# A change to a kernel

A Trainium2 kernel in raw Bass. Each change is traced through the code before it is run; then its result is given, and at the end why.

## The inputs

From the reference program:

~~~python
D_MODEL = 1024
BATCH = 1
SEQ = 512
DEPTH = 1
N_META = 16
GRID_W = 64
Q_BLOCK = 128
HEAD_DIM = 64
ROPE_THETA = 10000.0
EPS = 1e-6
A_HEADS = 8
A_KV_HEADS = 2
A_GROUP = A_HEADS // A_KV_HEADS
A_WIDTH = A_HEADS * HEAD_DIM
A_KV_WIDTH = A_KV_HEADS * HEAD_DIM
B_HEADS = 4
B_VDIM = 2 * HEAD_DIM
B_WIDTH = B_HEADS * B_VDIM
MIX_WIDTH = A_WIDTH + B_WIDTH
IN_WIDTH = A_WIDTH + 2 * A_KV_WIDTH + 3 * B_WIDTH
D_FF = -(-8 * D_MODEL // (3 * 256)) * 256
MLA_HEADS = 8
MLA_Q_RANK = 384
MLA_KV_RANK = 256
MLA_NOPE_DIM = 64
MLA_ROPE_DIM = 32
MLA_V_DIM = 64
MLA_QK_DIM = MLA_NOPE_DIM + MLA_ROPE_DIM
FOX_HEADS = 8
FOX_HEAD_DIM = 64
FOX_WIDTH = FOX_HEADS * FOX_HEAD_DIM
MIX_WIDTH_2 = MLA_HEADS * MLA_V_DIM + FOX_WIDTH
BLOCK_Q = 128
IN_SPLITS = (MLA_Q_RANK, MLA_KV_RANK, MLA_ROPE_DIM, FOX_WIDTH, FOX_WIDTH, FOX_WIDTH, FOX_HEADS)
IN_WIDTH_2 = sum(IN_SPLITS)
PEER_HEADS = 8
N_KEYS = 128
N_EXPERTS = N_KEYS * N_KEYS
PEER_QDIM = 256
PEER_HALF = PEER_QDIM // 2
def setup_inputs(seed=0):
    out = dict(first_inputs(seed))
    for name, value in second_inputs(seed + 1).items():
        if name != "x":
            out[name + "_2"] = value
    return out
def setup_inputs(seed=0):
    import zlib
    import numpy as np
    out = dict(_drawn_inputs(seed))
    spreads = {}
    factors = {'a_q_norm_g': 8.0,
     'a_k_norm_g': 8.0,
     'b_lambda_k1': 8.0,
     'b_lambda_q2': 8.0,
     'b_ada_2': 7.54,
     'norm1_g_2': 8.0,
     'mla_qa_g_2': 8.0,
     'mla_kva_g_2': 8.0,
     'w_uq_2': 2.899,
     'mla_q_g_2': 8.0,
     'mla_k_g_2': 8.0,
     'fox_q_g_2': 8.0,
     'fox_k_g_2': 8.0,
     'norm2_g_2': 8.0}
    for name, (base, spread) in spreads.items():
        noise = np.random.default_rng([zlib.crc32(name.encode()), seed]).standard_normal(out[name].shape)
        drawn = base * np.exp(spread * noise) if base else spread * noise
        out[name] = __import__('jax').numpy.asarray(drawn.astype(out[name].dtype))
    for name, factor in factors.items():
        out[name] = (out[name] * factor).astype(out[name].dtype)
    return out
~~~

## The kernel

This version passes the check below. Parts that the changes do not touch are left out, as marked.

~~~python
from contextlib import ExitStack
import numpy as np
import concourse.bass as bass
from concourse import mybir
ALU = mybir.AluOpType
ACT = mybir.ActivationFunctionType
F32 = mybir.dt.float32
F32R = mybir.dt.float32r
I32 = mybir.dt.int32
U32 = mybir.dt.uint32
AX = mybir.AxisListType
P = 128
D = 1024
KD = D // P
# ... lines 15 to 21 left out
HD = 64
# ... lines 23 to 29 left out
PH, TOPK, NKEYS = 8, 16, 128
SLOTS = PH * TOPK
DT = T - 1
DN = DT * P
# ... lines 34 to 41 stand in the diff
FIRST_ROW, LAST_ROW = 4, NE - AHEAD
LOW = -3.0e38
MASK = -(2.0 ** 100)
CH = 2048
# ... lines 46 to 53 left out
WR = 6
C_G1, C_GF, C_N1, C_N2, C_BADA, C_QA, C_KVA, NCOL = 0, 8, 16, 24, 32, 80, 83, 85
K_ID, K_TRIU, K_MASK, K_ONES, K_IOTA, K_FREQ, NCONST = 0, 128, 256, 384, 512, 528, 544
# ... lines 57 to 64 left out
def build(nc, wst, wada, x_in, meta_in, cols_in, rowsa_in, rowsb_in, rope_in, const_in, pos_in,
          subk_in, peer_u, peer_v, out):
    ctx = ExitStack()
    with ctx:
        def sb(name, shape, dt=F32):
            return ctx.enter_context(nc.sbuf_tensor(name, shape, dt))
        def sem(name):
            return ctx.enter_context(nc.semaphore(name))
        def cut(arena, at, *dims):
            n = int(np.prod(dims))
            v = arena[:, at:at + n]
            if len(dims) == 2:
                return v.rearrange("p (a b) -> p a b", a=dims[0])
            if len(dims) == 3:
                return v.rearrange("p (a b c) -> p a b c", a=dims[0], b=dims[1])
            return v
        def over(ap, n):
            return ap.unsqueeze(len(ap.shape)).broadcast_to([*ap.shape, n])
        def each(ap, n):
            return ap.unsqueeze(1).broadcast_to([ap.shape[0], n, *ap.shape[1:]])
        ps = ctx.enter_context(nc.psum_tensor("ps", [P, 8, 512], F32))
        x = sb("x", [P, T, D])
        big_at = -(-nc.sbuf_base // 32) * 32
        big = sb("big", [P, WR * CH + 4224])
        r2 = sb("r2", [P, 17312])
        r2_at = big_at + 4 * (WR * CH + 4224)
        assert nc.sbuf_base == r2_at + 4 * 17312
        r1 = sb("r1", [P, 11360])
# ... lines 93 to 104 left out
        ident = const[:, K_ID:K_ID + P]
# ... lines 106 to 110 left out
        ring = cut(big, 0, WR, CH)
        hT = cut(big, WR * CH, KD, KEYS)
        qz = cut(r1, 0, 16, 512)
        kTa = cut(r1, 8192, 2, KEYS)
        kTb = cut(r1, 8192 + 2 * KEYS, 4, KEYS)
# ... lines 116 to 136 left out
        aT = cut(r1, 0, NF, 512)
        sg = cut(r2, 7168, 2, 512)
        xn1 = cut(r1, 4096, 2, D)
# ... lines 140 to 162 left out
        kT_mla = cut(r1, 0, 8, 512)
        kT_fox = cut(r1, 4096, 8, 512)
        v_fox = cut(r1, 8192, T, 512)
# ... lines 166 to 169 left out
        qktok = [[cut(r2, at, 8, MLA_QK), cut(r2, at + 768, 8, MLA_QK)] for at in (12960, 14496)]
# ... lines 171 to 175 left out
        latn = cut(big, WR * CH, 640)
        latT = cut(big, WR * CH + 640, 2, 5 * P)
        msq = cut(big, WR * CH + 1920, 2, 8, MLA_QK)
        rp = cut(big, WR * CH + 3456, 4, 8, 16)
        pair_r = cut(halves("pair_r", big_at + 4 * (WR * CH + 3968), 2 * P), 0, 2, P)
        prob2 = cut(big, WR * CH, 4, 512)
        probT2 = cut(big, WR * CH + 2048, 2, 512)
        trig = cut(r1, 10240, 5, T * 16)
        fst = cut(r1, 10560, 3, 16, 4)
        mst = cut(r1, 10752, 3, T, 16)
        logf = cut(r1, 10944, 3, 32)
        fcum = cut(r1, 11040, 2, T, 8)
        lst = cut(r1, 11104, 3, 8)
        sst2 = sst
        qpT = cut(r1, 0, 4, 512)
        subk = cut(r1, 2048, 16, P)
# ... lines 192 to 195 left out
        gtmp = cut(r1, 10240, 2, 256)
        keys = cut(r1, 10720, NKEYS)
# ... lines 198 to 200 left out
        uraw = cut(r2, 9216, UR, D)
        uT_hi = cut(halves("uT_hi", r2_at + 4 * (9216 + UR * D), D), 0, 2, KD // 2, P)
        uT_lo = cut(halves("uT_lo", r2_at + 4 * (10240 + UR * D), D), 0, 2, KD // 2, P)
        x_flat = x.rearrange("p t d -> p (t d)")
        act_ring = ([x_flat[:, DN * s:DN * s + DN] for s in range(INX)]
                    + [r2[:, DN * (AHEAD - 1 - s):DN * (AHEAD - s)] for s in range(INX, AHEAD)])
        topv = cut(r2, 14336, 2, TOPK)
        spare = cut(r2, 14368, 2, P)
        cand = cut(r2, 14624, 2, NCAND)
        bestv = cut(r2, 14896, TOPK)
        topi = cut(r2, 14912, T, 2 * SLOTS).bitcast(U32)
# ... lines 212 to 220 stand in the diff
        rank_bits = cut(r2, 14368, 2, SLOTS).bitcast(U32)
        ranks = cut(r2, 14624, 2, SLOTS)
# ... lines 223 to 229 stand in the diff
        v_hi = cut(halves("v_hi", big_at + 4 * 5632, 2 * D), 0, 2, D)
        vraw = cut(r1, 0, VR, D)
        v_lo = cut(halves("v_lo", r1_at, VR * D), 0, VR, D)
        urows = [cut(big, 8192 + D * i, D) for i in range(RW)]
        vrows = [cut(big, 8192 + D * (RW + i), D) for i in range(RW)]
        yacc = cut(big, 8192 + 2 * RW * D, 2, D)
        hot3 = cut(r1, 3072, TOPK, 16)
        ranks3 = cut(r1, 3328, 2, TOPK)
        bits3 = cut(r1, 3360, 2, TOPK).bitcast(U32)
        topf3 = cut(r1, 3392, 2, TOPK)
        wrap3 = cut(r1, 3424, TOPK)
        e3 = cut(r1, 3440, 2, TOPK)
        expf = cut(r1, 3472, TOPK)
        idx = cut(r1, 3488, SLOTS).bitcast(U32)
        dots = cut(r1, 3616, SLOTS)
# ... lines 245 to 251 stand in the diff
        w_load = [sem(f"w_load{i}") for i in range(WR)]
        w_used = sem("w_used")
        setup_pool, setup_dve, rope_ready = sem("setup_pool"), sem("setup_dve"), sem("rope_ready")
        ln_rms, ln_xn, ln_tr, ln_hT = sem("ln_rms"), sem("ln_xn"), sem("ln_tr"), sem("ln_hT")
# ... lines 256 to 281 left out
            sem(n) for n in ("s2_ready", "max2", "exp2", "pt2", "pt2_done", "av2", "o2_done"))
        h2_tr, h2_ev, qp_acc, qp_ev, sk_acc, sk_ev = (
            sem(n) for n in ("h2_tr", "h2_ev", "qp_acc", "qp_ev", "sk_acc", "sk_ev"))
# ... lines 285 to 291 stand in the diff
        keys_acc, u_tr, u_hi_done, u_lo_done, v_hi_done, v_lo_done = (
            sem(n) for n in ("keys_acc", "u_tr", "u_hi_done", "u_lo_done", "v_hi_done", "v_lo_done"))
        a_acc, a_ready, w_done, ew_hi_done, ew_lo_done, v_acc = (
            sem(n) for n in ("a_acc", "a_ready", "w_done", "ew_hi_done", "ew_lo_done", "v_acc"))
# ... lines 296 to 300 left out
        ranks_ready, hot_ready = sem("ranks_ready"), sem("hot_ready")
# ... lines 302 to 304 left out
        def chunk(eng, c):
            eng.wait_ge(w_load[c % WR], 16 * (c // WR + 1))
# ... lines 307 to 336 left out
        def rows_at(i):
            return [n for n in range(len(rows3)) if row_step(n) == i]
        dots_step = [row_step(rows3.index((0, 16 * h + 15))) for h in range(PH)]
# ... lines 340 to 349 stand in the diff
        @block.sync
        def _(sp):
            for t in range(T):
                sp.dma_start(x[:, t, :], x_in[t]).then_inc(x_in_s[t], 16)
            for c in range(WR):
                sp.dma_start(ring[:, c, :], wst[c]).then_inc(w_load[c], 16)
            whole = (NCHUNK - WR) // WR
            with sp.Fori(0, whole) as i:
                for c in range(WR):
                    sp.wait_ge(w_used, i * WR + (c + 1))
                    sp.dma_start(ring[:, c, :], wst[bass.ds(i * WR + (WR + c), 1), :, :].rearrange("a p n -> p (a n)")
                                 ).then_inc(w_load[c], 16)
            for c in range(WR * (whole + 1), NCHUNK):
                sp.wait_ge(w_used, c - WR + 1)
                sp.dma_start(ring[:, c % WR, :], wst[c]).then_inc(w_load[c % WR], 16)
            def load_u(j):
                if j >= UR:
                    sp.wait_ge(u_tr, 2 * (j - UR) + 2)
                sp.dma_start(uraw[:, j % UR, :], u_by_key[:, j, :]).then_inc(u_load[j % UR], 16)
            def load_v(i):
                if i >= VR:
                    sp.wait_ge(v_acc, i - VR + 1)
# ... lines 372 to 399 stand in the diff
                load_u(j)
            for i in range(NE):
                if i + AHEAD + UR < NE:
                    load_u(i + AHEAD + UR)
                if i + VR < NE:
                    load_v(i + VR)
                if i % GB == GB - 1 and i // GB + 2 < NE // GB:
                    load_gates(i // GB + 2)
                if i == LAST_ROW + 4:
                    sp.wait_ge(u_row, SLOTS)
                    sp.wait_ge(v_row, SLOTS)
                    sp.wait_ge(x_out, 16 * T)
                    for t in range(T):
                        sp.dma_start(xback[t], xd[t]).then_inc(x_back, 16)
            sp.wait_ge(y_ready, 1)
            sp.dma_start(out[DT], xback[DT]).then_inc(y_out, 16)
            for t in range(DT):
                sp.wait_ge(y_ready, t + 2)
                sp.dma_start(out[t], xback[t]).then_inc(y_out, 16)
            sp.wait_ge(y_out, 16 * T)
        @block.gpsimd
        def _(pool):
# ... lines 422 to 454 left out
            def slot_keys(t):
                pool.wait_ge(ranks_ready, t + 1)
                for a in range(2 if t else 1):
                    hk = hot[:, a].rearrange("p (h k) r -> p h k r", h=PH)
                    mk = pool.tensor_tensor(hk, hk, each_pick(a), ALU.mult)
                mk.then_inc(hot_ready, 1)
            slot_keys(0)
            for t in range(DT):
                pool.wait_ge(slot_ready, t + 1)
                for c in range(NCH):
# ... lines 465 to 476 stand in the diff
                    pool.wait_ge(idx_ready, n // TOPK + 1)
                if n >= RW:
                    pool.wait_ge(done, n - RW + 1)
# ... lines 480 to 482 left out
        def _(act):
# ... lines 484 to 491 left out
            def norm(layer, tiles, junk):
                for t in tiles:
# ... lines 494 to 504 left out
                    src = xmeta[0:n, :] if t == T else x[:, t, :]
                    act.activation(junk[0:n, t % 2, :], src, ACT.Square, scale=1 / 32, bias=zero[0:n, :],
# ... lines 507 to 517 left out
            def pj_evac(j):
# ... lines 519 to 524 left out
                if n in (0, 1, 3, 4):
                    h = 4 * n if n < 2 else 8 + 4 * (n - 3)
                    act.activation(qz[0:64, h:h + 4:2, s:s + P], b[0:64], ACT.Copy)
                    act.activation(qz[64:P, h + 1:h + 4:2, s:s + P], b[64:P], ACT.Copy).then_inc(pj_ev, 1)
                elif n == 2:
                    act.activation(kTa[:, :, s:s + r], b[:, :, 0:r], ACT.Copy).then_inc(pj_ev, 1)
                else:
                    act.activation(kTb[:, 2 * (n - 5):2 * (n - 5) + 2, s:s + r], b[:, :, 0:r],
                                   ACT.Copy).then_inc(pj_ev, 1)
            for j, (n, t) in enumerate(pj_jobs):
# ... lines 535 to 537 left out
                if n < 7:
# ... lines 539 to 544 left out
                    if n == 2:
                        act.activation(va[0:r, t, :], b[:, P:256], ACT.Copy)
                    act.activation(raw[0:r, j % 3, 0:w], b[:, 0:w], ACT.Copy)
                else:
                    act.activation(vb[0:r, t, (n - 7) * 256:(n - 6) * 256], b, ACT.Copy)
# ... lines 550 to 556 left out
            def high_part(c):
# ... lines 558 to 560 left out
                act.activation(high_of(c), ring[:, c % WR, :], ACT.Copy).then_inc(w_hi_done, 1)
# ... lines 562 to 569 left out
            def prob_evac(p):
# ... lines 571 to 573 left out
                act.activation(probT[:, p % 2, 0:512], ps[:, 4 + p % 2, :], ACT.Copy).then_inc(pta_done, 1)
# ... lines 575 to 585 left out
            def mix_and_norm(first, layer, junk):
                for t in range(T + 1):
                    if t < T:
                        act.wait_ge(mixt_tr, first + t + 1)
                        act.activation(h_hi[:, :, t * P:(t + 1) * P],
                                       ps[:, 0:2, :].rearrange("p a (b n) -> p (a b) n", n=P),
                                       ACT.Copy).then_inc(mixt_ev, 1)
# ... lines 593 to 599 left out
            def high_act(g):
                if g >= 2:
                    act.wait_ge(w_used, W_DOWN + g - 1)
                act.activation(a_hi[:, g % 2], aT[:, 2 * g:2 * g + 2, :], ACT.Copy).then_inc(a_hi_done, 1)
# ... lines 604 to 607 left out
            for f in range(NF):
# ... lines 609 to 615 left out
                for g in range(2):
                    if f == gate_at[g] + 1:
                        act.wait_ge(gate_acc, g + 1)
                        act.activation(gates[:, g, :].rearrange("p (a b) -> p a b", a=2),
                                       ps[:, 4 + 2 * g:6 + 2 * g, :], ACT.Copy).then_inc(gate_ev, 1)
# ... lines 621 to 631 left out
            def fx_evac(k):
# ... lines 633 to 636 left out
                act.activation(dst[:, h:h + 4, t * P:(t + 1) * P],
                               ps[:, k % 4, :].rearrange("p (a n) -> p a n", a=4), ACT.Copy).then_inc(fx_ev, 1)
            def latent_squares(t):
                for i, (at, n) in enumerate(((0, QR), (QR, KVR))):
                    act.drain()
                    act.activation(lat_junk[:, 0:n], lat[:, t, at:at + n], ACT.Square, scale=n ** -0.5, bias=zero[:],
# ... lines 643 to 646 left out
            for j in range(9 * T):
# ... lines 648 to 653 left out
                if n < 3:
                    first = 256 * ((n + 2) % 3)
                    w = min(256, LAT - first)
                    act.activation(lat[:, t, first:first + w], b[:, 0:w], ACT.Copy)
                elif n < 7:
# ... lines 659 to 663 left out
                    act.activation(fraw[:, k % 2, :], b, ACT.Copy)
                else:
                    act.activation(v_fox[:, t, 256 * (n - 7):256 * (n - 6)], b, ACT.Copy)
# ... lines 667 to 682 left out
            act.activation(pair_r[:, 0, :], ident, ACT.Copy)
            act.activation(pair_r[:, 1, :], maskt, ACT.Copy)
            def latent_evac(t):
                for g in range(4):
                    dst = qT_mla if g < 2 else kT_mla
                    act.wait_ge(mq_tr, 4 * t + g + 1)
                    act.activation(dst[0:MLA_QK, 4 * (g % 2):4 * (g % 2) + 4, t * P:(t + 1) * P],
                                   ps[0:MLA_QK, 6 + g % 2, :].rearrange("p (a n) -> p a n", a=4),
                                   ACT.Copy).then_inc(mq_ev, 1)
            for t in range(T):
# ... lines 693 to 702 left out
                act.activation(qtok, ps[:, 2:4, 0:384].rearrange("p a (b n) -> p a b n", n=MLA_QK), ACT.Copy)
                kv = ps[:, 4:6, :].rearrange("p a (b n) -> p (a b) n", n=P)
                act.activation(ktok[:, :, 0:64], kv[:, :, 0:64], ACT.Copy)
                act.activation(v_mla[:, t, :].rearrange("p (h n) -> p h n", h=8), kv[:, :, 64:P], ACT.Copy)
                act.activation(ktok[:, :, 64:96], each(lat[:, t, 640:672], 8), ACT.Copy)
# ... lines 708 to 717 left out
            for i in range(T * HEADS2 + 1):
# ... lines 719 to 727 left out
                if i >= 1:
# ... lines 729 to 733 left out
                    act.activation(probT2[:, u % 2, 0:n], ps[:, 2 + u % 2, 0:n], ACT.Copy).then_inc(pt2_done, 1)
            mix_and_norm(T, 3, xn4)
            act.wait_ge(h2_tr, 1)
            act.activation(h2.rearrange("p (a b) -> p a b", a=2), ps[:, 4:6, :], ACT.Copy).then_inc(h2_ev, 1)
            def u_high(s):
# ... lines 739 to 745 stand in the diff
                if i >= 2:
                    act.wait_ge(v_acc, i - 1)
                act.activation(v_hi[:, i % 2, :], vraw[:, i % VR, :], ACT.Copy).then_inc(v_hi_done, 1)
            def w_high(i):
                act.wait_ge(w_done, i + 1)
                if i >= 2:
                    act.wait_ge(v_acc, i - 1)
                act.activation(ew_hi[:, i % 2, :], w_of[:, i % 2, :], ACT.Copy).then_inc(ew_hi_done, 1)
            def gelu(j):
                act.wait_ge(a_acc, 2 * j + 2)
                if j >= AHEAD:
                    act.wait_ge(w_done, j - AHEAD + 1)
                act.activation(act_ring[j % AHEAD], ps[:, 0, 0:DN], ACT.Gelu_apprx_tanh,
                               bias=zero[:]).then_inc(a_ready, 1)
            for c in range(17):
                if c < 16:
# ... lines 762 to 764 left out
                    act.activation(qpT[:, c % 4, :], ps[:, c % 4, :], ACT.Copy).then_inc(qp_ev, 1)
                if c >= 1:
                    act.wait_ge(sk_acc, c)
                    act.activation(scf[:, :, (c - 1) * P:c * P],
                                   ps[:, 4 + (c - 1) % 4, :].rearrange("p (t n) -> p t n", t=T),
# ... lines 770 to 776 stand in the diff
                gelu(j)
            def gate_exps(t):
                act.wait_ge(top_done, 8 * DT - DT + t + 1)
                act.activation(gate[:, t, :], gate[:, t, :], ACT.Exp, bias=zero[:]).then_inc(gate_exp, 1)
            act.wait_ge(x_out, 16 * T)
            u_high(0)
            for j in range(9):
                hidden_evac(j)
# ... lines 785 to 813 stand in the diff
                act.wait_ge(top3, h + 1)
                g = gate[:, DT, TOPK * h:TOPK * h + TOPK]
                act.activation(g, g, ACT.Exp, bias=zero[:]).then_inc(gate3, 1)
# ... lines 817 to 820 left out
            for i in range(NE):
                s = 2 * (i + AHEAD)
                if i + AHEAD - 1 < NE:
                    gelu(i + AHEAD - 1)
                if s + 1 < 2 * NE:
                    u_high(s + 1)
# ... lines 827 to 829 left out
                if s + 2 < 2 * NE:
                    u_high(s + 2)
# ... lines 832 to 837 left out
        def _(v):
# ... lines 839 to 841 left out
            def norm(layer, tiles, buf):
                tiles = list(tiles)
                def scaled(t):
# ... lines 845 to 848 left out
                    src = xmeta[0:n, :] if t == T else x[:, t, :]
                    v.tensor_scalar(buf[0:n, t % 2, :], src, lnst[0:n, 2, o:o + 1], None, ALU.mult).then_inc(ln_xn, 1)
                def evac(t):
# ... lines 852 to 854 left out
                    src = ps[:, b:b + 2, :].rearrange("p a (b n) -> p (a b) n", n=P)[:, :, 0:n]
                    dst = hT[:, :, t * P:t * P + n]
                    g = [cols[:, C_G1:C_G1 + KD], cols[:, C_GF:C_GF + KD], gs[:, 0, :], gs[:, 1, :]][layer]
                    if layer == 0:
                        v.tensor_tensor(dst, src, over(g, n), ALU.mult).then_inc(ln_hT, 1)
                        return
                    if layer == 3:
                        shift = mod[:, 24:24 + KD]
                        v.tensor_tensor(dst, src, over(g, n), ALU.mult)
                        v.drain()
                        v.tensor_tensor(dst, dst, over(shift, n), ALU.add).then_inc(ln_hT, 1)
                        return
                    at = slice(t * P, t * P + n)
                    full, high, low = (h_full if layer == 1 else h2_full)[:, :, at], h_hi[:, :, at], (h_lo if layer == 1 else h2_lo)[:, :, at]
                    v.tensor_tensor(full, src, over(g, n), ALU.mult)
                    v.drain()
                    if layer == 2:
                        v.tensor_tensor(full, full, over(mod[:, 0:KD], n), ALU.add)
# ... lines 873 to 887 left out
            for kind in range(4):
                for sw in range(2):
                    v.tensor_tensor(rope[:, 2 * kind + sw], ropec[:, 2 * (kind // 2) + sw],
                                    each(ropeg[:, 2 * kind + sw, :], 5), ALU.mult)
# ... lines 892 to 901 left out
            def pj_rope(j):
# ... lines 903 to 909 left out
                src = raw[0:r, j % 3, 0:w].rearrange("p (h d) -> p h d", h=hh)
                a = xr[0:r, 0:w].rearrange("p (h d) -> p h d", h=hh)
                v.tensor_tensor(a, src, over(qst[0:r, j % 4, 2, 0:hh], HD), ALU.mult)
# ... lines 913 to 917 left out
                v.tensor_tensor(straight, a, each(rope[0:r, 2 * kind, t, :], hh), ALU.mult)
                v.tensor_tensor(swapped[:, :, :, 0], a2[:, :, :, 1], each(tb[:, :, 0], hh), ALU.mult)
                v.tensor_tensor(swapped[:, :, :, 1], a2[:, :, :, 0], each(tb[:, :, 1], hh), ALU.mult)
# ... lines 921 to 952 left out
            def mixed_low(first, t, low):
                v.wait_ge(mixt_ev, first + t + 1)
                at = slice(t * P, (t + 1) * P)
                v.tensor_tensor(low[:, :, at], ps[:, 0:2, :].rearrange("p a (b n) -> p (a b) n", n=P),
                                h_hi[:, :, at].bitcast(F32), ALU.subtract).then_inc(mixt_lo, 1)
# ... lines 958 to 980 left out
            def head_out(i):
# ... lines 982 to 988 left out
                else:
                    at = 512 + P * h
# ... lines 991 to 1010 left out
            for t in range(T):
# ... lines 1012 to 1019 left out
                v.scalar_tensor_tensor(out=o, in0=o, scalar=1.0 - LAM_INIT,
                                       in1=each(rowsa[:, 0:P], 4), op0=ALU.mult, op1=ALU.mult).then_inc(mix_ready, 1)
# ... lines 1022 to 1051 left out
            for f in range(NF):
# ... lines 1053 to 1062 left out
                for g in range(2):
                    if f == gate_at[g] - 1:
# ... lines 1065 to 1069 left out
                        v.tensor_copy(gbc, over(mod[:, 24 * g + 16:24 * g + 24], P)).then_inc(gbc_ready, 1)
# ... lines 1071 to 1074 left out
            for t in range(T):
                for half in range(2):
                    v.wait_ge(down_acc, 2 * t + half + 1)
                    xs = x[:, t, 512 * half:512 * half + 512]
                    v.tensor_tensor(xs, xs, ps[:, 2 * t + half, :], ALU.add).then_inc(down_add, 1)
# ... lines 1080 to 1107 left out
            for q, quarter in ((2, 0.25), (3, 0.0)):
# ... lines 1109 to 1115 left out
                src = ang
                for part in (PI2_A, PI2_B, PI2_C):
                    v.scalar_tensor_tensor(out=red, in0=turn, scalar=-part, in1=src, op0=ALU.mult, op1=ALU.add)
                    v.drain()
                    src = red
# ... lines 1121 to 1133 left out
            for k in range(17):
# ... lines 1135 to 1141 left out
                if k >= 1:
# ... lines 1143 to 1149 left out
                    src = fraw[:, q % 2, :].rearrange("p (h d) -> p h d", h=4)
# ... lines 1151 to 1158 left out
                    at = HD if isk else HD + 1
# ... lines 1160 to 1183 left out
            for t in range(T):
# ... lines 1185 to 1199 left out
                cos = each(trig[:, 0, 16 * t:16 * t + 16], 8)
                sin = each(trig[:, 1, 16 * t:16 * t + 16], 8)
# ... lines 1202 to 1248 left out
            for t in range(DT):
# ... lines 1250 to 1269 left out
            def pair_tops(t, h):
# ... lines 1271 to 1273 left out
                v.tensor_tensor(c0[:, 16:NCAND].rearrange("p (a b) -> p a b", a=15), over(topv[:, 0, 1:16], 8),
                                each(topv[:, 1, 0:8], 15), ALU.add)
# ... lines 1276 to 1296 left out
            def rank_hot(a):
                v.tensor_tensor(hot[:, a], over(ranks[:, a, :], TOPK), each(iota, SLOTS), ALU.is_equal)
                return v.drain()
            def tile_ranks(t):
                v.tensor_copy(topf.rearrange("p a s -> p (a s)"), topi[:, t, :])
                pair_ranks(besti[:, t, :], rank_bits, ranks, wrap)
                if t == 0:
                    rank_hot(0).then_inc(ranks_ready, 1)
                    rank_hot(1)
                else:
                    rank_hot(0)
                    rank_hot(1).then_inc(ranks_ready, 1)
            def tile_picks(t):
                v.wait_ge(gate_exp, t + 1)
                g = gate[:, t, :].rearrange("p (h k) -> p h k", h=PH)
                v.tensor_reduce(gst[:, 0, PH * t:PH * t + PH], g, AX.X, ALU.add)
                v.drain()
                v.reciprocal(gst[:, 1, PH * t:PH * t + PH], gst[:, 0, PH * t:PH * t + PH])
                v.drain()
                v.tensor_tensor(g, g, over(gst[:, 1, PH * t:PH * t + PH], TOPK), ALU.mult)
                if t == 0:
                    hk = hot[:, 1].rearrange("p (h k) r -> p h k r", h=PH)
                    v.tensor_tensor(hk, hk, each_pick(1), ALU.mult)
                    v.drain()
                v.wait_ge(hot_ready, t + 1)
                v.tensor_reduce(picks[t], hot, AX.X, ALU.add)
# ... lines 1323 to 1329 stand in the diff
                v.tensor_tensor(v_lo[:, i % VR, :], vraw[:, i % VR, :], v_hi[:, i % 2, :].bitcast(F32),
                                ALU.subtract).then_inc(v_lo_done, 1)
            def w_mul(i):
                b = i // GB
                if i % GB == 0:
                    v.wait_ge(g_in[b % 2], 16 * (b // 2 + 1))
# ... lines 1336 to 1343 stand in the diff
                                ALU.subtract).then_inc(ew_lo_done, 1)
            def hidden_low(steps):
                for j in steps:
                    u_low(2 * j + 1)
                    u_low(2 * j + 2)
            for h in range(PH):
                v.wait_ge(sk_ev, 2 * h + 2)
                for t in range(DT):
# ... lines 1352 to 1354 left out
                    u = DT * h + t - 16
                    if u == 0:
                        u_low(0)
                    if u >= 0:
                        hidden_low([u])
            tile_ranks(0)
            hidden_low([8])
            v.wait_ge(keys_acc, 1)
            v.tensor_scalar(keys, ps[:, 2, 0:NKEYS], 1.0, None, ALU.subtract)
            v.drain()
            tile_picks(0)
            hidden_low([9])
            for t in range(DT):
# ... lines 1368 to 1388 stand in the diff
            def picks3(h):
                for a in range(2):
                    v.tensor_copy(topf3[:, a, :], topi[:, DT, SLOTS * a + TOPK * h:SLOTS * a + TOPK * h + TOPK])
                pair_ranks(besti[:, DT, TOPK * h:TOPK * h + TOPK], bits3, ranks3, wrap3)
                for a in range(2):
                    v.tensor_tensor(hot3, over(ranks3[:, a, :], TOPK), each(iota, TOPK), ALU.is_equal)
                    v.drain()
                    v.tensor_tensor(hot3, hot3, each(topf3[:, a, :], TOPK), ALU.mult)
# ... lines 1397 to 1399 left out
                v.scalar_tensor_tensor(out=expf, in0=e3[:, 0, :], scalar=float(NKEYS), in1=e3[:, 1, :], op0=ALU.mult, op1=ALU.add)
                v.drain()
                v.tensor_copy(idx[:, TOPK * h:TOPK * h + TOPK], expf).then_inc(idx_ready, 1)
            def weights3(h):
                at = slice(TOPK * h, TOPK * h + TOPK)
                s = DT * PH + h
                v.wait_ge(gate3, h + 1)
                v.tensor_reduce(gst[:, 0, s:s + 1], gate[:, DT, at], AX.X, ALU.add)
# ... lines 1408 to 1411 left out
                v.scalar_tensor_tensor(out=wts[:, at], in0=dots[:, at], scalar=gst[:, 1, s:s + 1], in1=gate[:, DT, at],
# ... lines 1413 to 1433 left out
            def finish3():
                v.drain()
                v.tensor_tensor(yacc[:, 0, :], yacc[:, 0, :], yacc[:, 1, :], ALU.add)
                v.drain()
                v.tensor_tensor(yacc[:, 0, :], yacc[:, 0, :], gates[:, 1, :], ALU.mult)
                v.drain()
# ... lines 1440 to 1446 stand in the diff
                s = 2 * (i + AHEAD)
                todo = rows_at(i)
                if i + 1 < NE:
                    w_mul(i + 1)
                if s + 1 < 2 * NE:
                    u_low(s + 1)
# ... lines 1453 to 1457 left out
                if s + 2 < 2 * NE:
                    u_low(s + 2)
                for n in todo[1:]:
                    row3(n)
                for h, part in tops_at(i):
                    if part == 0:
                        key_tops(DT, h)
                        v.drain()
                    elif part == 1:
                        pair_tops(DT, h).then_inc(top3, 1)
# ... lines 1468 to 1473 left out
            for t in range(DT):
# ... lines 1475 to 1480 left out
        def _(pe):
            pe.wait_ge(const_in_s, 32)
            def norm(layer, tiles, buf):
                for t in tiles:
# ... lines 1485 to 1494 left out
                    for k in range(KD):
                        mm = pe.transpose(ps[:, b + k // 4, P * (k % 4):P * (k % 4) + n],
                                          buf[0:n, t % 2, P * k:P * k + P], ident[0:n, 0:n])
# ... lines 1498 to 1505 left out
            def pj_transposes(j):
# ... lines 1507 to 1511 left out
                for c in range(2):
                    mm = pe.transpose(ps[:, j % 4, P * c:P * c + r], tok[0:r, j % 3, P * c:P * c + P], ident[0:r, 0:r])
# ... lines 1514 to 1537 left out
            def prob_transposes(i):
# ... lines 1539 to 1547 left out
                for k in range(T):
                    pe.transpose(ps[:, 4 + i % 2, P * k:P * k + P], pr[:, P * k:P * k + P], ident)
                mm = pe.transpose(ps[0:META, 6 + i % 2, 0:P], pr[:, 512:KEYS], ident)
# ... lines 1551 to 1684 left out
            def latent_out(t):
                for g in range(4):
# ... lines 1687 to 1690 left out
                    for c in range(4):
                        mm = pe.transpose(ps[0:MLA_QK, 6 + g % 2, P * c:P * c + P], buf[:, 4 * (g % 2) + c, :], ident)
                    mm.then_inc(mq_tr, 1)
            for t in range(T):
                pe.wait_ge(la_n, t + 1)
                for k in range(5):
                    bank, at = (0, P * k) if k < 3 else (1, P * (k - 3))
                    mm = pe.transpose(ps[:, bank, at:at + P], latn[:, P * k:P * k + P], ident)
# ... lines 1699 to 1703 left out
                for half in range(2):
                    for k in range(3):
                        pe.matmul(ps[:, 2 + half, 0:384], lT[:, k, :], uq[k][:, 384 * half:384 * half + 384],
                                  start=(k == 0), stop=(k == 2))
                for half in range(2):
                    for k in range(2):
                        mm = pe.matmul(ps[:, 4 + half, :], lT[:, 3 + k, :], ukv[:, k, 512 * half:512 * half + 512],
# ... lines 1711 to 1718 left out
            for i in range(NU + 2):
# ... lines 1720 to 1729 left out
                if 1 <= i <= NU:
# ... lines 1731 to 1734 left out
                    for k in range(u // HEADS2 + 1):
                        mm = pe.transpose(ps[:, 2 + u % 2, P * k:P * k + P], prob2[:, u % 4, P * k:P * k + P], ident)
# ... lines 1737 to 1751 left out
            for k in range(KD):
                mm = pe.transpose(ps[:, 4 + k // 4, P * (k % 4):P * (k % 4) + P], hT[:, k, DT * P:T * P], ident)
# ... lines 1754 to 1777 left out
                    mm.then_inc(sk_acc, 1)
            def u_transposes(s):
                if s >= 2 * NE:
                    return
# ... lines 1782 to 1792 stand in the diff
                pe.wait_ge(u_lo_done, s + 1)
                if half == 0 and j:
                    pe.wait_ge(a_ready, j)
                for k in range(KD // 2):
                    for i, (w, h) in enumerate(passes((uT_hi[:, s % 2], uT_lo[:, s % 2]), (hd_hi, hd_lo))):
                        mm = pe.matmul(ps[:, 0, 0:DN], w[:, k, :], h[:, KD // 2 * half + k, :],
                                       start=(half == 0 and k == 0 and i == 0), stop=(half == 1 and k == KD // 2 - 1 and i == 2))
                mm.then_inc(a_acc, 1)
            def experts_in(j):
                for half in range(2):
                    u_transposes(2 * j + half + 1)
                    hidden(2 * j + half)
            def experts_out(i, tiles):
                pe.wait_ge(v_lo_done, i + 1)
                pe.wait_ge(ew_lo_done, i + 1)
                for t in tiles:
                    for half in range(2):
                        for n, (vv, w) in enumerate(passes((v_hi[:, i % 2], v_lo[:, i % VR]), (ew_hi[:, i % 2], ew_lo[:, i % 2]))):
                            mm = pe.matmul(ps[:, 2 + 2 * t + half, :], w[:, P * t:P * t + P], vv[:, 512 * half:512 * half + 512],
                                           start=(i == 0 and n == 0), stop=(i == NE - 1 and n == 2))
                if tiles[-1] == DT - 1:
# ... lines 1814 to 1823 stand in the diff
            pe.wait_ge(hd_ready, DT)
            pe.matmul(ps[:, 2, 0:NKEYS], ones, triu, start=True, stop=True).then_inc(keys_acc, 1)
            u_transposes(0)
# ... lines 1827 to 1850 stand in the diff
                    u_transposes(s + 1)
                    experts_out(i, [0])
                    hidden(s)
# ... lines 1854 to 1862 left out
def kernel(**inputs):
# ... lines 1864 to 1913 left out
    arrays = {
# ... lines 1915 to 1917 left out
        "subk_in": g["sub_keys_2"].reshape(16, NKEYS, P).transpose(2, 0, 1).reshape(P, CH),
# ... lines 1919 to 1922 left out
    args = {n: nc.dram_tensor(n, a.shape, _mybir.dt.from_np(a.dtype), kind="ExternalInput").ap()
            for n, a in arrays.items()}
    out = nc.dram_tensor("out", (T, P, D), F32, kind="ExternalOutput").ap()
# ... lines 1926 to 1928 left out
~~~

## The check

Each version is built for the chip and then run in the instruction-level simulator with its race detector on. The run must end, and the outputs must be finite and agree with the reference within bounds. A version can fail by a data race, a semaphore race, a deadlock, NaN or inf, wrong values, a read of memory that it has not written, or a refusal by the build. The simulator fills memory that was never written with NaN and refuses most reads of bytes that still belong to an earlier tile.

## Change 1, to the kernel above

~~~diff
--- before.py
+++ after.py
@@ -34,8 +34,10 @@
 NE = NKEYS
 AHEAD = 26
 INX = 10
-BEFORE = (11, 15, 19, 26)
-CHUNK = 8
+FIRST = 11
+EVERY = 8
+HT = P // 2
+CHUNK = 4
 NCH = P // CHUNK
 UR, VR, GB, RW = 3, 3, 4, 3
 NCAND = 16 + 15 * 8
@@ -212,9 +214,9 @@
         besti = cut(r2, 15936, T, SLOTS).bitcast(U32)
         gate = cut(r2, 16448, T, SLOTS)
         gst = cut(r2, 16960, 2, T * PH)
-        stage = cut(big, 0, NKEYS, P)
-        one = [[cut(r1, CHUNK * P * (2 * b + a), CHUNK, P) for a in range(2)] for b in range(2)]
-        one_pair = [cut(r1, 2 * CHUNK * P * b, 2, CHUNK, P) for b in range(2)]
+        stage = [cut(big, NKEYS * HT * b, NKEYS, HT) for b in range(2)]
+        one = [[cut(r1, CHUNK * P * (2 * b + a), CHUNK, P) for a in range(2)] for b in range(4)]
+        one_pair = [cut(r1, 2 * CHUNK * P * b, 2, CHUNK, P) for b in range(4)]
         slotT = [gates[:, 0, 0:384], gates[:, 0, 384:768], r1[:, 10240:10624]]
         xback = [cut(big, 8192 + D * i, D) for i in range(T)]
         hot = cut(r2, 0, 2, SLOTS, TOPK)
@@ -223,7 +225,7 @@
         wrap = cut(big, NKEYS * P, SLOTS)
         topf = cut(r1, 11104, 2, SLOTS)
         picks = [v.rearrange("p (a s) -> p a s", a=2) for v in (gates[:, 0, 768:1024], r1[:, 10848:11104], rowsb[:, 0:256])]
-        gring = cut(big, 0, 2, DT, GB * P)
+        gring = cut(big, 0, 2, 2 * DT, GB * HT)
         w_of = cut(big, 4096, 2, DN)
         ew_lo = cut(halves("ew_lo", big_at + 4 * 4096, 2 * DN), 0, 2, DN)
         ew_hi = cut(halves("ew_hi", big_at + 4 * (4096 + 2 * DN), 2 * DN), 0, 2, DN)
@@ -245,7 +247,7 @@
         wts = cut(r1, 3744, SLOTS)
         u_by_key, v_by_key = (w.rearrange("(a b) d -> a b d", b=NKEYS) for w in (peer_u, peer_v))
         xd = nc.dram_tensor("xd", (T, P, D), F32).ap()
-        gd = nc.dram_tensor("gd", (DT, P, NKEYS * P), F32).ap()
+        gd = nc.dram_tensor("gd", (2 * DT, P, NKEYS * HT), F32).ap()
         x_in_s = [sem(f"x_in{t}") for t in range(5)]
         const_in_s, rope_in_s, rowsb_in_s = sem("const_in_s"), sem("rope_in_s"), sem("rowsb_in_s")
         crow_in_s, subk_in_s = sem("crow_in_s"), sem("subk_in_s")
@@ -285,7 +287,7 @@
         hd_ready, top_done, gate_exp, picks_ready, slot_tr, slot_ready = (
             sem(n) for n in ("hd_ready", "top_done", "gate_exp", "picks_ready", "slot_tr", "slot_ready"))
         keys_equal, one_ready, g_acc, g_ev = (sem(n) for n in ("keys_equal", "one_ready", "g_acc", "g_ev"))
-        g_out = [sem(f"g_out{q}") for q in range(4)]
+        g_out = [[sem(f"g_out{b}{q}") for q in range(4)] for b in range(2)]
         g_in = [sem(f"g_in{i}") for i in range(2)]
         u_load = [sem(f"u_load{i}") for i in range(UR)]
         v_load = [sem(f"v_load{i}") for i in range(VR)]
@@ -340,10 +342,15 @@
         head_step = [max(3 * h, row_step(rows3.index((0, 16 * h))) - 10) for h in range(PH)]
         def tops_at(i):
             return [(h, part) for h in range(PH) for part in range(3) if i == head_step[h] + part]
-        def stage_free(eng, t):
-            if t:
+        def stage_free(eng, n):
+            if n >= 2:
                 for q in range(4):
-                    eng.wait_ge(g_out[q], 16 * t)
+                    eng.wait_ge(g_out[n % 2][q], 16 * (n // 2))
+        def gates_out(eng, q):
+            for b in range(2):
+                eng.wait_ge(g_out[b][q], 16 * DT)
+        def in_bank(s):
+            return 3 if s % 2 and s < 2 * AHEAD else 1
         def each_pick(a):
             return topf[:, a, :].rearrange("p (h r) -> p h r", h=PH).unsqueeze(2).broadcast_to([P, PH, TOPK, TOPK])
         block = ctx.enter_context(nc.Block())
@@ -372,28 +379,23 @@
                 sp.dma_start(vraw[:, i % VR, :], v_by_key[:, i, :]).then_inc(v_load[i % VR], 16)
             def load_gates(b):
                 if b % 8 == 0:
-                    sp.wait_ge(g_out[b // 8], 16 * DT)
+                    gates_out(sp, b // 8)
                 if b >= 2:
                     sp.wait_ge(w_done, GB * (b - 1))
                 sp.dma_start(gring[:, b % 2],
-                             gd[:, :, GB * P * b:GB * P * b + GB * P].rearrange("t p n -> p t n")).then_inc(g_in[b % 2], 16)
+                             gd[:, :, GB * HT * b:GB * HT * b + GB * HT].rearrange("t p n -> p t n")).then_inc(g_in[b % 2], 16)
             sp.wait_ge(mixt_tr, 2 * T)
             for j in range(UR):
                 load_u(j)
             sp.wait_ge(out_add, 8 * T)
             for t in range(T):
                 sp.dma_start(xd[t], x[:, t, :]).then_inc(x_out, 16)
-            for j in range(UR, BEFORE[0] + UR):
+            for j in range(UR, AHEAD):
                 load_u(j)
-            for j in range(BEFORE[0] + UR, BEFORE[1] + UR):
-                load_u(j)
-            for j in range(BEFORE[1] + UR, BEFORE[2] + UR):
-                load_u(j)
-            sp.wait_ge(g_acc, 2 * DT * NCH)
+            sp.wait_ge(g_acc, DT * NCH)
             for i in range(VR):
                 load_v(i)
-            for j in range(BEFORE[2] + UR, AHEAD + 1):
-                load_u(j)
+            load_u(AHEAD)
             for b in range(2):
                 load_gates(b)
             for j in range(AHEAD + 1, AHEAD + UR):
@@ -465,12 +467,12 @@
                     n = t * NCH + c
                     pool.wait_ge(keys_equal, n + 1)
                     at = 2 * P + CHUNK * c
-                    pool.tensor_tensor(one[n % 2][1], one[n % 2][1], over(slotT[t][:, at:at + CHUNK], NKEYS), ALU.mult
+                    pool.tensor_tensor(one[n % 4][1], one[n % 4][1], over(slotT[t][:, at:at + CHUNK], NKEYS), ALU.mult
                                        ).then_inc(one_ready, 1)
-                    if t == 0 and c in (3, 9):
-                        slot_keys(c // 6 + 1)
+                    if t < DT - 1 and c == 2:
+                        slot_keys(t + 1)
             for q in range(2, 4):
-                pool.wait_ge(g_out[q], 16 * DT)
+                gates_out(pool, q)
             for kind, n in rows3:
                 rows, got, done, table = ((urows, u_in, u_row, peer_u), (vrows, v_in, v_row, peer_v))[kind]
                 if kind == 0 and n % TOPK == 0:
@@ -739,7 +741,7 @@
                 act.wait_ge(u_tr, s + 1)
                 if s >= 2:
                     act.wait_ge(a_acc, s - 1)
-                act.activation(uT_hi[:, s % 2], ps[:, 1, :].rearrange("p (k n) -> p k n", k=KD // 2), ACT.Copy
+                act.activation(uT_hi[:, s % 2], ps[:, in_bank(s), :].rearrange("p (k n) -> p k n", k=KD // 2), ACT.Copy
                                ).then_inc(u_hi_done, 1)
             def v_high(i):
                 act.wait_ge(v_load[i % VR], 16 * (i // VR + 1))
@@ -770,7 +772,7 @@
                                    ACT.Copy).then_inc(sk_ev, 1)
             def slots_evac(t):
                 act.wait_ge(slot_tr, t + 1)
-                act.activation(slotT[t], ps[:, 2 + t % 2, 0:384], ACT.Copy).then_inc(slot_ready, 1)
+                act.activation(slotT[t], ps[:, 2, 0:384], ACT.Copy).then_inc(slot_ready, 1)
             def hidden_evac(j):
                 u_high(2 * j + 1)
                 u_high(2 * j + 2)
@@ -785,29 +787,32 @@
                 if j in (5, 6, 7):
                     gate_exps(j - 5)
             slots_evac(0)
-            for j in range(9, BEFORE[0]):
+            for j in range(9, FIRST):
                 hidden_evac(j)
             for t in range(DT):
-                stage_free(act, t)
                 for c in range(NCH):
-                    for half in range(2):
-                        n = 2 * (t * NCH + c) + half
-                        at = CHUNK * c + 4 * half
-                        act.wait_ge(g_acc, n + 1)
-                        act.activation(stage[:, :, at:at + 4].rearrange("p e t -> p t e"),
-                                       ps[:, 4 + n % 4, :].rearrange("p (t e) -> p t e", t=4), ACT.Copy).then_inc(g_ev, 1)
-                    if t == 0 and c in (8, 14):
-                        slots_evac(c // 7)
-                act.wait_ge(g_ev, 2 * NCH * (t + 1))
-                for q in range(4):
-                    act.dma_start(gd[t][:, 4096 * q:4096 * q + 4096], stage[:, 32 * q:32 * q + 32, :].rearrange("p e t -> p (e t)")
-                                  ).then_inc(g_out[q], 16)
-                for j in range(BEFORE[t], BEFORE[t + 1]):
-                    if j < AHEAD - 1:
-                        hidden_evac(j)
-                    else:
-                        u_high(2 * j + 1)
-                        u_high(2 * j + 2)
+                    n = t * NCH + c
+                    h, at = n * CHUNK // HT, n * CHUNK % HT
+                    if at == 0:
+                        stage_free(act, h)
+                    act.wait_ge(g_acc, n + 1)
+                    act.activation(stage[h % 2][:, :, at:at + CHUNK].rearrange("p e t -> p t e"),
+                                   ps[:, 4 + n % 4, :].rearrange("p (t e) -> p t e", t=CHUNK), ACT.Copy).then_inc(g_ev, 1)
+                    if t < DT - 1 and c == 16:
+                        slots_evac(t + 1)
+                    if at + CHUNK == HT:
+                        act.wait_ge(g_ev, n + 1)
+                        for q in range(4):
+                            act.dma_start(gd[h][:, 32 * HT * q:32 * HT * q + 32 * HT],
+                                          stage[h % 2][:, 32 * q:32 * q + 32, :].rearrange("p e t -> p (e t)")).then_inc(g_out[h % 2][q], 16)
+                    if n % EVERY == EVERY - 1:
+                        hidden_evac(FIRST + n // EVERY)
+            for j in range(FIRST + DT * NCH // EVERY, AHEAD):
+                if j < AHEAD - 1:
+                    hidden_evac(j)
+                else:
+                    u_high(2 * j + 1)
+                    u_high(2 * j + 2)
             w_high(0)
             v_high(0)
             def gate_exp3(h):
@@ -1323,7 +1328,7 @@
                 v.drain().then_inc(picks_ready, 1)
             def u_low(s):
                 v.wait_ge(u_hi_done, s + 1)
-                v.tensor_tensor(uT_lo[:, s % 2], ps[:, 1, :].rearrange("p (k n) -> p k n", k=KD // 2),
+                v.tensor_tensor(uT_lo[:, s % 2], ps[:, in_bank(s), :].rearrange("p (k n) -> p k n", k=KD // 2),
                                 uT_hi[:, s % 2].bitcast(F32), ALU.subtract).then_inc(u_lo_done, 1)
             def v_low(i):
                 v.wait_ge(v_hi_done, i + 1)
@@ -1336,8 +1341,8 @@
                 v.wait_ge(a_ready, i + 1)
                 if i >= 2:
                     v.wait_ge(v_acc, i - 1)
-                v.tensor_tensor(w_of[:, i % 2, :].rearrange("p (t n) -> p t n", t=DT), gring[:, b % 2, :, P * (i % GB):P * (i % GB) + P],
-                                act_ring[i % AHEAD].rearrange("p (t n) -> p t n", t=DT), ALU.mult).then_inc(w_done, 1)
+                v.tensor_tensor(w_of[:, i % 2, :].rearrange("p (t n) -> p t n", t=2 * DT), gring[:, b % 2, :, HT * (i % GB):HT * (i % GB) + HT],
+                                act_ring[i % AHEAD].rearrange("p (t n) -> p t n", t=2 * DT), ALU.mult).then_inc(w_done, 1)
             def w_low(i):
                 v.wait_ge(ew_hi_done, i + 1)
                 v.tensor_tensor(ew_lo[:, i % 2, :], w_of[:, i % 2, :], ew_hi[:, i % 2, :].bitcast(F32),
@@ -1368,21 +1373,24 @@
                 v.wait_ge(slot_ready, t + 1)
                 for c in range(NCH):
                     n = t * NCH + c
-                    if n == 2:
+                    if n == 3:
                         hidden_low([10])
-                    if n >= 2:
-                        v.wait_ge(g_acc, 2 * (n - 1))
+                    if n >= 4:
+                        v.wait_ge(g_acc, n - 3)
                     e12 = slotT[t][:, 0:2 * P].rearrange("p (a s) -> p a s", a=2)[:, :, CHUNK * c:CHUNK * c + CHUNK]
-                    v.tensor_tensor(one_pair[n % 2], each(keys, 2 * CHUNK).rearrange("p (a s) n -> p a s n", a=2), over(e12, NKEYS),
+                    v.tensor_tensor(one_pair[n % 4], each(keys, 2 * CHUNK).rearrange("p (a s) n -> p a s n", a=2), over(e12, NKEYS),
                                     ALU.is_equal).then_inc(keys_equal, 1)
-                    if t == 0 and c in (3, 9):
-                        tile_ranks(c // 6 + 1)
-                    if t == 0 and c in (6, 12):
-                        tile_picks(c // 6)
-                    if t and c == 1:
-                        hidden_low(range(BEFORE[t - 1], BEFORE[t]))
-            hidden_low(range(BEFORE[DT - 1], AHEAD))
-            v.wait_ge(g_out[1], 16 * DT)
+                    if t < DT - 1 and c == 2:
+                        tile_ranks(t + 1)
+                    if t < DT - 1 and c == 6:
+                        tile_picks(t + 1)
+                    j = FIRST + n // EVERY - 1
+                    if n > EVERY and n % EVERY == 1:
+                        u_low(2 * j + 1)
+                    if n > EVERY and n % EVERY == 2:
+                        u_low(2 * j + 2)
+            hidden_low(range(FIRST + DT * NCH // EVERY - 1, AHEAD))
+            gates_out(v, 1)
             w_mul(0)
             v_low(0)
             w_low(0)
@@ -1440,7 +1448,7 @@
                 v.wait_ge(x_back, 16 * T)
                 v.tensor_tensor(xback[DT], xback[DT], yacc[:, 0, :], ALU.add).then_inc(y_ready, 1)
             for q in range(4):
-                v.wait_ge(g_out[q], 16 * DT)
+                gates_out(v, q)
             v.memset(yacc, 0.0)
             v.wait_ge(h2_ev, 1)
             for i in range(NE):
@@ -1782,11 +1790,12 @@
                 j, half = s // 2, s % 2
                 if half == 0:
                     pe.wait_ge(u_load[j % UR], 16 * (j // UR + 1))
-                if s:
-                    pe.wait_ge(u_lo_done, s)
+                before = s - 2 if s <= 2 * AHEAD else s - 1
+                if before >= 0:
+                    pe.wait_ge(u_lo_done, before + 1)
                 for k in range(KD // 2):
                     at = P * (KD // 2 * half + k)
-                    mm = pe.transpose(ps[:, 1, P * k:P * k + P], uraw[:, j % UR, at:at + P], ident)
+                    mm = pe.transpose(ps[:, in_bank(s), P * k:P * k + P], uraw[:, j % UR, at:at + P], ident)
                 mm.then_inc(u_tr, 1)
             def hidden(s):
                 j, half = s // 2, s % 2
@@ -1814,10 +1823,10 @@
                     mm.then_inc(v_acc, 1)
             def slot_transposes(t):
                 pe.wait_ge(picks_ready, t + 1)
-                if t >= 2:
-                    pe.wait_ge(slot_ready, t - 1)
+                if t >= 1:
+                    pe.wait_ge(slot_ready, t)
                 for k, src in enumerate((picks[t][:, 0, :], picks[t][:, 1, :], gate[:, t, :])):
-                    mm = pe.transpose(ps[:, 2 + t % 2, P * k:P * k + P], src, ident)
+                    mm = pe.transpose(ps[:, 2, P * k:P * k + P], src, ident)
                 mm.then_inc(slot_tr, 1)
             pe.wait_ge(qp_ev, 16)
             pe.wait_ge(sk_ev, 16)
@@ -1827,24 +1836,24 @@
             for j in range(9):
                 experts_in(j)
             slot_transposes(0)
-            for j in range(9, BEFORE[0]):
+            for j in range(9, FIRST):
                 experts_in(j)
             for t in range(DT):
                 for c in range(NCH):
                     n = t * NCH + c
                     pe.wait_ge(one_ready, n + 1)
-                    for half in range(2):
-                        u = 2 * n + half
-                        if u >= 4:
-                            pe.wait_ge(g_ev, u - 3)
-                        for k in range(4):
-                            mm = pe.matmul(ps[:, 4 + u % 4, P * k:P * k + P], one[n % 2][0][:, 4 * half + k, :],
-                                           one[n % 2][1][:, 4 * half + k, :], start=True, stop=True)
-                        mm.then_inc(g_acc, 1)
-                    if t == 0 and c in (8, 14):
-                        slot_transposes(c // 7)
-                for j in range(BEFORE[t], BEFORE[t + 1]):
-                    experts_in(j)
+                    if n >= 4:
+                        pe.wait_ge(g_ev, n - 3)
+                    for k in range(CHUNK):
+                        mm = pe.matmul(ps[:, 4 + n % 4, P * k:P * k + P], one[n % 4][0][:, k, :], one[n % 4][1][:, k, :],
+                                       start=True, stop=True)
+                    mm.then_inc(g_acc, 1)
+                    if t < DT - 1 and c == 16:
+                        slot_transposes(t + 1)
+                    if n % EVERY == EVERY - 1:
+                        experts_in(FIRST + n // EVERY)
+            for j in range(FIRST + DT * NCH // EVERY, AHEAD):
+                experts_in(j)
             for i in range(NE):
                 s = 2 * (i + AHEAD)
                 if i + AHEAD < NE:
~~~

### Trace

Step 1. Hunks in order.
- Constants: CHUNK 8 to 4, so NCH = 32; FIRST = 11, EVERY = 8, HT = 64. DT = 3 gives 96 gate chunks.
- `stage` becomes two halves of 8192 words in `big`; `one`/`one_pair` become four slots in r1.
- `gring` is [2, 6, 256] and `gd` is (6, P, 8192).
- `g_out` becomes [b][q]. New helpers: `gates_out`, `in_bank`.
- SP: load order; `g_acc` threshold 96; `gates_out` before every eighth gate load.
- Pool: n % 4 slots, `slot_keys` at c == 2, `gates_out` for q = 2, 3.
- ACT: `u_high` bank; `slotT` from bank 2; new gate loop, with DMAs per half and hidden work every 8 chunks.
- DVE: `u_low` bank, `w_mul` views, loop order, `gates_out(v, 1)`, then all q before the `yacc` memset.
- PE: transposes wait two back, slot transposes in bank 2, one bank per chunk.

Step 2. Sizes and shapes. `one` ends at 512*8 = 4096, as before. `stage` ends at 16384, where `wrap` begins. `gring` takes 2*6*256 = 3072 words, below `w_of` at 4096. In `w_mul` all three operands are [P, 6, 64], and half h = 2t + c//16 keeps token order. `gd[h]` holds (key, token), so 256*b is four keys. The shapes agree.

Step 3. Gate chunk ring. DVE n = 4 waits `g_acc` >= 1, so matmul 0 has finished with slot 0; at n = 95 it waits for 92. PE n = 4 waits `g_ev` >= 1 before bank 4. `load_v` waits for `g_acc` 96 before writing r1 0..3072, so the last reader is done.

Step 4. Does bank 3 collide? For s = 2 the wait is `u_lo_done` >= 1, and s = 3 waits for 2: both cover the previous reader of the same bank. s = 51 uses bank 3 and waits for 50. s = 52 is bank 1 and waits for 51; s = 53 is bank 1 and waits for 53. `experts_out(0)` writes bank 3 only after `hidden(51)`, whose `pe.wait_ge(u_lo_done, s + 1)` asks for 52. Queries used bank 3 earlier, and `qp_ev` 16 closes that.

Step 5. Slot transposes in bank 2: t = 1 waits `slot_ready` >= 1, so tile 0 is evacuated. `keys` is read from bank 2 before DVE raises `picks_ready`.

Step 6. Deadlock? PE's `experts_in(10)` needs `u_low(21)`, which DVE issues at n = 3 ahead of any `g_acc` wait. After n = 7 PE enters `experts_in(11)`; `hidden(23)` needs `u_low(23)`, issued at DVE n = 9 behind `g_acc` >= 6, already met. `u_low(24)` at n = 10 needs 7. The last in-loop pair is j = 21 at n = 89, 90; the tail runs 22..25. All 53 steps s = 0..52 are covered. Picks for tile 1 come at n = 6 and their transpose at n = 16; tile 2 has 38 and 48. No cycle appears.

Step 7. Does an early `gelu` overwrite `hot` (r2 0..4096)? Slot 14 starts at 384*11 = 4224, clear. Slot 15 starts at 3840 and overlaps; `gelu(15)` follows ACT's n = 39, which depends on DVE's n = 39 equality, issued after `tile_picks(2)` and its drain at n = 38. Ordered.

Step 8. Stage reuse. h = 2 waits `g_out[0][q]` >= 16, h = 3 `g_out[1][q]` >= 16, h = 4 `g_out[0][q]` >= 32, h = 5 `g_out[1][q]` >= 32. Each semaphore has one DMA in flight, and the totals are 48 = 16*DT. The counts hold.

Step 9. After the gates, who frees which bytes? Formerly q covered 4096 words: q = 0 was `gring`, q = 1 was `w_of`, `ew_*` and `v_hi`, q = 2, 3 the row buffers. Now block q of half b is 8192*b + 2048*q. Thus `stage[0]` has q0 0..2048, q1 2048..4096, q2 4096..6144, q3 6144..8192; `stage[1]` q0 starts at 8192.

Step 10. DVE writes `w_of[0]` at 4096..4480 in `w_mul(0)`, bytes read by the h = 4, q = 2 DMA. Before it stand `gates_out(v, 1)`, which is `g_out[0][1]` and `g_out[1][1]`, and `g_in[0]`, behind which SP waited only for q = 0. `stage_free` for h = 5 asks only `g_out[1]` >= 32. Nothing on this path waits for `g_out[0][2]` at 48.

Step 11. The same mismatch elsewhere. `load_gates(1)` writes 1536..3072 after waiting for q = 0 only, while h = 4, q = 1 reads from 2048. Pool's gather into `urows[0]` at 8192 waits for q = 2 and 3, while h = 5, q = 0 reads 8192..10240. ACT's `v_high(0)` writes 5632..6656, across q2 and q3 of `stage[0]`.

Step 12. Does queue order close these? The waited h = 5 DMAs are issued later on the same ACT queue than h = 4. The Trainium skill's DMA page says completion is not FIFO per issuing engine, and that two DMAs through one engine are unordered beyond the completion semaphore. It also says the increment is strongly ordered behind earlier writes of the same SDMA engine, which for equal 16-engine copies makes stale data unlikely in practice. That is no wait on the semaphores that guard these bytes. Sixteen chunks separate the h = 4 copy from its overwrite, so wrong values are improbable; a detector going by semaphores would still flag it.

Step 13. Weighing. Slots, banks, shapes and loop order close. The per-q waits kept their old meaning while the block addresses moved, so `load_gates(1)`, `w_mul(0)`, `v_high(0)` and the Pool gathers touch staging bytes whose outgoing DMA no wait covers. The forecast is a data race, probably at `load_gates(1)` or `w_mul(0)`; the remaining doubt is whether same-queue order counts as ordering.

Verdict before the run: it fails with a data race (chance of passing: 30 in 100).

### Result

The version passed the check. It also gave the right result on a Trainium2 chip.

## Why change 1 passed

A near version failed with a data race:

~~~text
RaceCondition: Single-core race (core 0)
READ(r2) without proper synchronization with prior op WRITE(r2) which is Activation instruction #807, but this READ is only synchronized with Activation instructions through #806.
Prior Instruction I-4285 : ACT Activation wait:S[a_acc]>=32 out=[dt.float32@r2_set+3840:[[17312, 128], [1, 384]]] in=[dt.float32@ps_set:[[4096, 128], [1, 384]], dt.float32@zero_set:[[1, 128], [1, 1]], 1, 0] func=ActivationFunctionType.Gelu_apprx_tanh  update:S[a_ready]++1
[cut]
~~~

From that version to this one:

~~~diff
--- before.py
+++ after.py
@@ -470,5 +470,5 @@
                     pool.tensor_tensor(one[n % 4][1], one[n % 4][1], over(slotT[t][:, at:at + CHUNK], NKEYS), ALU.mult
                                        ).then_inc(one_ready, 1)
-                    if t < DT - 1 and c == 6:
+                    if t < DT - 1 and c == 2:
                         slot_keys(t + 1)
             for q in range(2, 4):
@@ -1381,7 +1381,7 @@
                     v.tensor_tensor(one_pair[n % 4], each(keys, 2 * CHUNK).rearrange("p (a s) n -> p a s n", a=2), over(e12, NKEYS),
                                     ALU.is_equal).then_inc(keys_equal, 1)
+                    if t < DT - 1 and c == 2:
+                        tile_ranks(t + 1)
                     if t < DT - 1 and c == 6:
-                        tile_ranks(t + 1)
-                    if t < DT - 1 and c == 12:
                         tile_picks(t + 1)
                     j = FIRST + n // EVERY - 1
~~~

The tightest place is `hot`, r2 words 0 to 4096, against `act_ring` slot 15, which starts at 384*10 = 3840. `hidden_evac(FIRST + n // EVERY)` reaches j = 15 at n = 39. At t = 1, `if t < DT - 1 and c == 6:` runs `tile_picks(t + 1)` at n = 38, so its reduction of `hot` precedes the n = 39 equality. Pool's `one_ready`, PE's products and `a_acc` carry that order to the gelu.

In the near version `tile_picks(2)` stood at c == 12, n = 44. The message names an unsynchronised READ(r2) after the gelu with `S[a_acc]>=32` at `r2_set+3840`: 2*15 + 2 = 32, slot 15. The reader is not named; likely it is `v.tensor_reduce(picks[t], hot, AX.X, ALU.add)`.

The staging blocks hold too. `gates_out` waits for the second half's `g_out[1][q]` at 48, whose copy follows all h = 4 copies on ACT's queue. The Trainium skill's DMA page says a semaphore increment lands after every earlier write of that SDMA engine, and 128-partition copies use all 16 engines. `v_high(0)` gets this through `w_done` and `gates_out(v, 1)`.

The trace in hindsight. Step 12 went wrong. It cited the strongly ordered increment, then dismissed it as "no wait on the semaphores that guard these bytes". Every copy here spans 128 partitions, hence the same 16 engines, so the full count of a later copy covers the earlier ones. Non-FIFO completion bites when the later copy uses fewer engines. Step 12 itself named "equal 16-engine copies", yet still expected that "a detector going by semaphores would still flag it", which the run refutes.

Step 10's "Nothing on this path waits for `g_out[0][2]` at 48" is true by name only: `gates_out(v, 1)` waits for `g_out[1][1]` at 48, a later copy. Step 11 fails alike: SP waits for `g_out[1][0]`, Pool for `g_out[1][2]` and `g_out[1][3]`, all issued after the reads in question; `v_high(0)` follows `w_high(0)`. Step 13 rested on these.

Step 7 was right, and closed the place where the near version failed.

To carry over. When staging blocks move under per-block DMA semaphores, ask whether a full count already awaited belongs to a later copy on the same queue and the same 16 engines before calling an earlier copy uncovered. When work is interleaved by chunk number, compare the last reader's chunk with the chunk whose work overwrites the aliased slot.
